# A change to a kernel

A Trainium2 kernel in Tile. Each change is traced through the code before it is run; then its result is given, and at the end why.

## The inputs

From the reference program:

~~~python
D_MODEL = 1024
BATCH = 1
SEQ = 256
DEPTH = 2
HEAD_DIM = 64
FOX_HEADS = 8
FOX_WIDTH = FOX_HEADS * HEAD_DIM
DIFF_HEADS = 4
DIFF_QK_WIDTH = DIFF_HEADS * 2 * HEAD_DIM
DIFF_V_DIM = 2 * HEAD_DIM
DIFF_V_WIDTH = DIFF_HEADS * DIFF_V_DIM
IN_SPLIT_SIZES = (FOX_WIDTH, FOX_WIDTH, FOX_WIDTH, FOX_HEADS, DIFF_QK_WIDTH, DIFF_QK_WIDTH, DIFF_V_WIDTH, D_MODEL, D_MODEL)
IN_SPLIT_POINTS = tuple(int(p) for p in np.cumsum(IN_SPLIT_SIZES)[:-1])
N_IN = int(sum(IN_SPLIT_SIZES))
FOX_V_OFFSET = 2 * FOX_WIDTH
DIFF_V_OFFSET = 3 * FOX_WIDTH + FOX_HEADS + 2 * DIFF_QK_WIDTH
BLOCK_Q = 128
REL_BUCKETS = 32
REL_MAX_DISTANCE = 128
FGATE_BIAS_INIT = 3.0
D_FF = 2816
N_EXPERTS = 8
TOP_K = 2
D_FF_EXPERT = 3584
LN_EPS = 1e-5
SUBLN_EPS = 1e-5
DEEPNORM_ALPHA = (2.0 * DEPTH) ** 0.25
DEEPNORM_BETA = (8.0 * DEPTH) ** -0.25
N_DENSE = (DEPTH + 1) // 2
N_MOE = DEPTH // 2
kernel_name = 'hybrid_fox_diffattn_deepnorm_moe'
~~~

The reference program's inputs, by name, type and shape:

~~~text
x: float32 [1, 256, 1024]
ln_in_g: float32 [1024]
ln_in_b: float32 [1024]
w_in: float32 [2, 1024, 5128]
b_fgate: float32 [2, 8]
lam_q1: float32 [2, 64]
lam_k1: float32 [2, 64]
lam_q2: float32 [2, 64]
lam_k2: float32 [2, 64]
subln_g: float32 [2, 128]
w_branch_fox: float32 [2, 512, 1024]
w_branch_diff: float32 [2, 512, 1024]
w_out: float32 [2, 1024, 1024]
ln_mix_g: float32 [2, 1024]
ln_mix_b: float32 [2, 1024]
rel_bias: float32 [32, 4]
w_ffn_gate_up: float32 [1, 1024, 5632]
w_ffn_down: float32 [1, 2816, 1024]
w_router: float32 [1, 1024, 8]
w_expert_gate_up: float32 [1, 8, 1024, 7168]
w_expert_down: float32 [1, 8, 3584, 1024]
ln_ffn_g: float32 [2, 1024]
ln_ffn_b: float32 [2, 1024]
~~~

## The kernel

This version passes the check below. Parts that the changes do not touch are left out, as marked.

~~~python
import math
from contextlib import ExitStack
import numpy as np
import concourse.bass as bass
from concourse import mybir
F32 = mybir.dt.float32
F32R = mybir.dt.float32r
BF = mybir.dt.bfloat16
I32 = mybir.dt.int32
AF = mybir.ActivationFunctionType
OP = mybir.AluOpType
AX = mybir.AxisListType.X
D = 1024
S = 256
DEPTH = 2
KT = D // 128
FOX = 512
D_FF = 2816
FK = D_FF // 128
NE = 8
FE = 3584
ALPHA = (2.0 * DEPTH) ** 0.25
EPS = 1e-5
# ... lines 24 to 30 stand in the diff
    n = np.maximum(dist, 0)
    large = 16 + (np.log(np.maximum(n, 1) / 16.0) / math.log(8.0) * 16.0).astype(np.int64)
    bucket = np.where(n < 16, n, np.minimum(large, 31))
# ... lines 34 to 40 stand in the diff
    rows[16:24, 3] = 1.0
    rows[24:32, 4] = 1.0
# ... lines 43 to 48 stand in the diff
        self.tc, self.nc, self.a = tc, tc.nc, a
        self.const = ctx.enter_context(tc.tile_pool(name="const", bufs=1))
        self.wp = ctx.enter_context(tc.tile_pool(name="wp", bufs=3))
        self.keep = ctx.enter_context(tc.tile_pool(name="keep", bufs=2))
        self.dram = ctx.enter_context(tc.tile_pool(name="scr", bufs=1, space=bass.MemoryType.DRAM))
        self.ps = ctx.enter_context(tc.tile_pool(name="ps", bufs=2, space=bass.MemoryType.PSUM))
        self.nraw, self.nw = 4, 3
    def bank(self, tag, bufs):
        return self.ps.tile([128, 512], F32, name=tag, tag=tag, bufs=bufs)
    def mm_bank(self):
        return self.bank("mm", 4)
    def tp_bank(self):
        return self.bank("tp", 2)
    def aux_bank(self):
        return self.bank("aux", 2)
    def mm(self, out, lhsT, rhs, start, stop):
        self.nc.tensor.matmul(out, lhsT, rhs, start=start, stop=stop)
    def gran(self, name, dt=F32):
        return self.wk.tile([128, 1024], dt, name=name, tag="g", bufs=self.ng)
    def hgran(self, name, dt=F32):
        return self.keep.tile([128, 1024], dt, name=name, tag="hT", bufs=4)
    def hrow(self, name, dt=F32):
        return self.keep.tile([128, D], dt, name=name, tag="h", bufs=4)
    def piece(self, src):
        nc = self.nc
        A, B = src.shape[1], src.shape[2]
        n = A * B
        raw = self.wp.tile([128, PW], F32, name="raw", tag="raw", bufs=self.nraw)
        nc.sync.dma_start(raw[:, :n].rearrange("p (a b) -> p a b", b=B), src)
        hi = self.wp.tile([128, PW], F32R, name="whi", tag="whi", bufs=self.nw)
        lo = self.wp.tile([128, PW], F32R, name="wlo", tag="wlo", bufs=self.nw)
        nc.scalar.activation(hi[:, :n], raw[:, :n], AF.Copy)
        nc.vector.tensor_sub(lo[:, :n], raw[:, :n], hi[:, :n].bitcast(F32))
        return (hi[:, :n].rearrange("p (a b) -> p a b", b=B),
                lo[:, :n].rearrange("p (a b) -> p a b", b=B))
    def tok(self, out, xT, k0, w, t, c0, c1, first, last):
        wh, wl = w
        n = wh.shape[1]
        xh, xl = xT
        for i in range(n):
            h = xh(k0 + i, t)
            self.mm(out, h, wh[:, i, c0:c1], first and i == 0, False)
            self.mm(out, h, wl[:, i, c0:c1], False, False)
            self.mm(out, xl(k0 + i, t), wh[:, i, c0:c1], False, last and i == n - 1)
    def feat(self, out, xT, k0, w, c0):
        wh, wl = w
# ... lines 95 to 101 left out
    def split(self, hi, lo, src):
        self.nc.scalar.activation(hi, src, AF.Copy)
        self.nc.vector.tensor_sub(lo, src, hi.bitcast(F32))
    def wide(self, name, gran):
        t = {}
        for part in "hl":
            for half in range(2):
                t[part, half] = gran(name + part + str(half), F32R)
        def get(part):
            def f(kt, tt):
                g = t[part, kt // 4]
                c = (kt % 4) * 256
                if tt is None:
                    return g[:, c:c + 256]
                return g[:, c + tt * 128:c + tt * 128 + 128]
            return f
        return t, (get("h"), get("l"))
    def put_T(self, t, src, kt0, tt):
# ... lines 120 to 122 left out
        half = kt0 // 4
# ... lines 124 to 130 left out
        nc.vector.tensor_scalar(yi, v.bitcast(I32), 1, None, op0=OP.logical_shift_right)
        nc.vector.tensor_scalar(yi, yi, -1, 0x5F3759DF, op0=OP.mult, op1=OP.add)
        for _ in range(3):
# ... lines 134 to 149 left out
    def layer_norm(self, r, gb):
# ... lines 151 to 157 left out
        nc.vector.tensor_scalar(ve, mv[:, 1:2], EPS, None, op0=OP.add)
        rstd = self.rsqrt(ve, 1)
        nc.vector.scalar_tensor_tensor(r, r, mv[:, 0:1], gb[0], op0=OP.subtract, op1=OP.mult)
        nc.vector.scalar_tensor_tensor(r, r, rstd, gb[1], op0=OP.mult, op1=OP.add)
        return r
    def setup(self):
        nc, a, c = self.nc, self.a, self.const
        pool = nc.gpsimd
        def pattern(name, shape, dt, base_val, cmp, fill, base, step, mult):
            x = c.tile(shape, dt, name=name)
            pool.memset(x, base_val)
            pool.affine_select(out=x, in_=x, compare_op=cmp, fill=fill, base=base,
                               pattern=[[step, shape[1]]], channel_multiplier=mult)
            return x
        self.ident = pattern("ident", [128, 128], F32, 0.0, OP.not_equal, 1.0, 0, -1, 1)
        anti = pattern("anti", [128, 128], F32, 0.0, OP.not_equal, 1.0, -127, 1, 1)
        self.uo = pattern("uo", [128, 256], F32, 1.0, OP.is_ge, 0.0, 0, 1, -1)
        mask = pattern("mask", [128, 128], F32, 0.0, OP.is_ge, BIG, 0, -1, 1)
        below = pattern("below", [128, 128], F32, 1.0, OP.is_gt, 0.0, 0, 1, -1)
        self.identb = c.tile([128, 128], BF, name="identb")
        nc.vector.tensor_copy(self.identb, self.ident)
        self.antir = c.tile([128, 128], F32R, name="antir")
        nc.vector.tensor_copy(self.antir, anti)
        self.maskb = c.tile([128, 128], BF, name="maskb")
        nc.vector.tensor_copy(self.maskb, mask)
        self.belowb = c.tile([128, 128], BF, name="belowb")
        nc.vector.tensor_copy(self.belowb, below)
        self.onesb = c.tile([128, 128], BF, name="onesb")
        pool.memset(self.onesb, 1.0)
# ... lines 187 to 192 stand in the diff
                           pattern=[[1, 8], [-1, 8]], channel_multiplier=0)
        self.lx = []
        for t in range(2):
# ... lines 196 to 202 stand in the diff
        rel = self.wk.tile([32, 4], F32, name="rel", bufs=1)
        nc.gpsimd.dma_start(rel, a["rel_bias"])
        hot = self.wk.tile([128, 512], F32, name="hot", tag="p", bufs=2)
        nc.gpsimd.dma_start(hot[:32, :384], a["c_band"][0:32])
        far = self.wk.tile([128, 512], F32, name="far", tag="p", bufs=2)
        nc.gpsimd.dma_start(far[:4, :384], a["c_band"][32:36])
        b = self.mm_bank()
        self.mm(b[:4, :384], rel, hot[:32, :384], True, True)
        band = self.wk.tile([128, 512], F32, name="band", tag="pT", bufs=2)
        nc.vector.tensor_add(band[:4, :384], b[:4, :384], far[:4, :384])
        scr = self.dram.tile([4, 384], F32, name="scr")
        nc.gpsimd.dma_start(scr, band[:4, :384])
# ... lines 215 to 222 stand in the diff
        nc, a = self.nc, self.a
        def bc(ap, n, name):
            x = self.wk.tile([128, n], F32, name=name, bufs=1)
            nc.gpsimd.dma_start(x, bass.AP(tensor=ap.tensor, offset=ap.offset, ap=[[0, 128], [1, n]]))
            return x
        lam_init = 0.8 - 0.6 * math.exp(-0.3 * l)
# ... lines 229 to 231 left out
        s2 = self.wk.tile([128, 2], F32, name="lam_s", bufs=1)
        for i in range(2):
            nc.vector.tensor_mul(lam4[2 * i], lam4[2 * i], lam4[2 * i + 1])
            nc.vector.tensor_reduce(s2[:, i:i + 1], lam4[2 * i], axis=AX, op=OP.add)
        nc.scalar.activation(s2, s2, AF.Exp)
        neg = self.wk.tile([128, 1], F32, name="lam_n", bufs=1)
        nc.vector.scalar_tensor_tensor(neg, s2[:, 1:2], -lam_init, s2[:, 0:1], op0=OP.add, op1=OP.subtract)
        nc.vector.tensor_scalar(sub, sub, 1.0 - lam_init, None, op0=OP.mult)
        return bf, neg, sub
    def forget(self, x):
# ... lines 242 to 245 left out
        nc.vector.scalar_tensor_tensor(e, x, -1.0, x, op0=OP.mult, op1=OP.min)
        nc.scalar.activation(e, e, AF.Exp)
        nc.vector.tensor_scalar(u, e, 1.0, None, op0=OP.add)
        nc.scalar.activation(ln, u, AF.Ln)
        nc.vector.tensor_scalar(w, u, -1.0, None, op0=OP.add)
        nc.vector.tensor_sub(w, e, w)
        nc.vector.reciprocal(c, u)
# ... lines 253 to 268 left out
        nc.vector.tensor_scalar(R, chf, r[:, 0:1], r[:, 2:3], op0=OP.mult, op1=OP.add)
        nc.vector.scalar_tensor_tensor(L, cl, r[:, 1:2], R, op0=OP.mult, op1=OP.add)
        nc.vector.tensor_scalar(R, chf, r[:, 3:4], r[:, 5:6], op0=OP.mult, op1=OP.add)
        nc.vector.scalar_tensor_tensor(R, cl, r[:, 4:5], R, op0=OP.mult, op1=OP.add)
        RA = []
        for b in range(2):
            x = self.hrow("cum_RA", F32R).rearrange("p (h k) -> p h k", k=256)
            nc.vector.tensor_tensor(x, R[:, None, :].to_broadcast([128, 4, 256]),
                                    r[:, 6 + 4 * b:10 + 4 * b, None].to_broadcast([128, 4, 256]), op=OP.mult)
            RA.append(x)
        return L, RA
    def softmax(self, b, n, w, tag):
# ... lines 281 to 283 left out
        nc.vector.tensor_reduce(m[:, :n], b3, axis=AX, op=OP.max, negate=True)
# ... lines 285 to 290 left out
    def blocks_T(self, p):
        b = self.tp_bank()
        for i in range(4):
            self.nc.tensor.transpose(b[:, i * 128:(i + 1) * 128], p[:, i * 128:(i + 1) * 128], self.ident)
        pT = self.wk.tile([128, 512], F32, name="pT", tag="pT", bufs=2)
        self.nc.scalar.activation(pT, b, AF.Copy)
        return pT
    def mixer(self, l, xT):
        nc, a, tc = self.nc, self.a, self.tc
        w = a["w_in"][l].rearrange("(k p) n -> p k n", p=128)
# ... lines 301 to 313 stand in the diff
            nc.vector.tensor_add(fg[:, t], vps[t, 1][:, 252:260], bf)
            nc.scalar.activation(v["f", t][:, 0:260], vps[t, 0][:, :260], AF.Copy)
            nc.scalar.activation(v["f", t][:, 260:512], vps[t, 1][:, :252], AF.Copy)
        qk = {}
        def proj(nm, c0, scale):
            qk[nm] = self.gran(nm)
            for i in range(2):
                wpc = self.piece(w[:, :, c0 + 256 * i:c0 + 256 * i + 256])
                b = self.mm_bank()
                for j in range(2):
                    self.feat(b[:, j * 256:(j + 1) * 256], xT, 0, wpc, j * 128)
                nc.scalar.activation(qk[nm][:, i * 512:(i + 1) * 512], b, AF.Copy, scale=scale)
# ... lines 326 to 330 left out
        for i in range(2):
            wpc = self.piece(w[:, 4 * i:4 * i + 4, C_DV:C_DV + 512])
            for t in range(2):
                if i == 0:
                    dps[t] = self.mm_bank()
                self.tok(dps[t], xT, 4 * i, wpc, t, 0, 512, i == 0, i == 1)
        for t in range(2):
            v["d", t] = self.wk.tile([128, 512], F32, name="dv", tag="v", bufs=4)
            nc.scalar.activation(v["d", t], dps[t], AF.Copy)
        proj("dq", C_DQ, 0.125)
        proj("dk", C_DK, 1.0)
        y = [self.gran(f"y{t}") for t in range(2)]
        for t in range(2):
            o = self.mm_bank()
# ... lines 345 to 372 left out
        for t in range(2):
            o = self.mm_bank()
            kw = 128 * (t + 1)
            for g, n in ([(0, 4)] if t == 0 else [(0, 2), (2, 2)]):
# ... lines 377 to 392 left out
                for i in range(n):
                    cs = slice(i * kw, (i + 1) * kw)
# ... lines 395 to 414 left out
        gate = {}
        for nm, c0 in (("a", C_GA), ("b", C_GB)):
            for half in range(2):
                gate[nm, half] = self.gran(f"gate{nm}")
        for i in range(4):
            for nm, c0 in (("a", C_GA), ("b", C_GB)):
                wpc = self.piece(w[:, :, c0 + 256 * i:c0 + 256 * i + 256])
# ... lines 422 to 432 left out
        for i in range(2):
            wpc = [self.piece(wb[j][:, :, 512 * i:512 * i + 512]) for j in range(2)]
            for jp in range(2):
                parts = []
# ... lines 437 to 446 left out
                cs = slice(jp * 512, jp * 512 + 512)
# ... lines 448 to 452 left out
    def residual(self, h, acc, t, gb):
        r = self.hrow("h")
        for hf in range(2):
            cs = slice(hf * 512, hf * 512 + 512)
            self.nc.vector.scalar_tensor_tensor(r[:, cs], h[:, cs], ALPHA, acc[hf], op0=OP.mult, op1=OP.add)
        return self.layer_norm(r, gb)
    def out_norm(self, h, xT, wsrc, nk, per, g, b, together):
        gb = self.gb_load(g, b)
        np_ = nk // per
        ps = {}
        hs = []
# ... lines 464 to 474 left out
        tt, hT = self.wide("hT", self.hgran)
        for t in range(2):
# ... lines 477 to 479 left out
            hs.append(hn)
            for q in range(2):
                self.put_T(tt, hn[:, q * 512:(q + 1) * 512], 4 * q, t)
        return hs, hT
    def ffn(self, xT):
# ... lines 485 to 487 left out
        for i in range(11):
            if i % 2 == 0:
                for part in "hl":
                    hg[part, i // 2] = self.gran("hf" + part, F32R)
            b = []
            for c0 in (256 * i, D_FF + 256 * i):
                wpc = self.piece(w[:, :, c0:c0 + 256])
                bk = self.mm_bank()
                for j in range(2):
                    self.feat(bk[:, j * 256:(j + 1) * 256], xT, 0, wpc, j * 128)
                b.append(bk)
            s = self.wk.tile([128, 512], F32, name="silu", tag="p", bufs=2)
            nc.scalar.activation(s, b[0], AF.Silu)
            nc.vector.tensor_mul(s, s, b[1])
            cs = slice((i % 2) * 512, (i % 2) * 512 + 512)
            self.split(hg["h", i // 2][:, cs], hg["l", i // 2][:, cs], s)
        def get(part):
            def f(kt, t):
                c = (kt % 4) * 256 + t * 128
# ... lines 507 to 519 stand in the diff
            cs = slice(kt * 8, kt * 8 + 8)
            xh, xl = xT[0](kt, None), xT[1](kt, None)
# ... lines 522 to 744 stand in the diff
            self.wk = ctx.enter_context(self.tc.tile_pool(name="dense", bufs=2))
            h, hT = self.dense(stop)
# ... lines 747 to 753 stand in the diff
        nc, a = self.nc, self.a
        x = a["x"][0]
        xs = []
        for t in range(2):
            r = self.hrow("h")
            nc.sync.dma_start(r, x[t * 128:(t + 1) * 128, :])
            xs.append(r)
# ... lines 761 to 764 left out
        tt, hT = self.wide("hT", self.hgran)
        for t in range(2):
            hn = self.layer_norm(xs[t], gb)
            h.append(hn)
# ... lines 769 to 771 left out
        for l in range(DEPTH):
            mT, wo = self.mixer(l, hT)
            h, hT = self.out_norm(h, mT, wo, KT, 2, a["ln_mix_g"][l], a["ln_mix_b"][l], 1)
            if stop == ("mix", l):
                return h, hT
            if l == 0:
                fT = self.ffn(hT)
                wd = a["w_ffn_down"][0].rearrange("(k p) n -> p k n", p=128)
                h, hT = self.out_norm(h, fT, wd, FK, 2, a["ln_ffn_g"][l], a["ln_ffn_b"][l], 8)
                if stop == ("ffn", l):
                    return h, hT
        return h, hT
_INS = ["x", "ln_in_g", "ln_in_b", "w_in", "b_fgate", "lam_q1", "lam_k1", "lam_q2", "lam_k2", "subln_g",
        "w_branch_fox", "w_branch_diff", "w_out", "ln_mix_g", "ln_mix_b", "rel_bias",
        "w_ffn_gate_up", "w_ffn_down", "w_router", "w_expert_gate_up", "w_expert_down",
        "ln_ffn_g", "ln_ffn_b"]
def kernel(**inputs):
# ... lines 789 to 793 left out
    band, rows = constants()
# ... lines 795 to 803 left out
~~~

## The check

Each version is built for the chip and then run in the instruction-level simulator with its race detector on. The run must end, and the outputs must be finite and agree with the reference within bounds. A version can fail by a data race, a semaphore race, a deadlock, NaN or inf, wrong values, a read of memory that it has not written, or a refusal by the build. The simulator fills memory that was never written with NaN and refuses most reads of bytes that still belong to an earlier tile. Tile gives a tile its slot at its first write; tiles of one tag take their slots in the order in which the code first writes them, while other ready work may be reordered; a deadlock over slots is found when the kernel is built. The race detector takes semaphore waits and drains, with what follows from them, as order. Queue order serves between TensorE's matmuls and transposes, except in the row-tile case below; on another engine it does not order a compute instruction's write after an earlier compute instruction's read, whatever the distance. It also counts as data races, when nothing orders them, two engines on one PSUM bank and 32-partition quadrant, reads included; two matmuls from different row tiles of one tiling mode into one bank and quadrant; and two Pool instructions in which different Q7 cores both read or both write the same 16 partitions, the cores being counted from each operand's start partition. A wait on an engine's compute instruction covers its earlier compute instructions. Most reads of SBUF or PSUM bytes last written under another tensor's name are refused, padding included.

## Change 1, to the kernel above

~~~diff
--- before.py
+++ after.py
@@ -24,7 +24,7 @@
 BIG = -1e30
 C_FQ, C_FK, C_FV, C_FG = 0, 512, 1024, 1536
 C_DQ, C_DK, C_DV, C_GA, C_GB = 1544, 2056, 2568, 3080, 4104
-PW = 2080
+PW = 2048
 def constants():
     j = np.arange(384)
     dist = 255 - j
@@ -34,7 +34,7 @@
     band = np.zeros((36, 384), np.float32)
     band[bucket, j] = (dist >= 0).astype(np.float32)
     band[32:36] = np.where(dist >= 0, 0.0, BIG).astype(np.float32)
-    rows = np.zeros((128, 14), np.float32)
+    rows = np.zeros((128, 30), np.float32)
     rows[0:8, 0] = 1.0
     rows[8:16, 1] = 1.0
     rows[16:32, 2] = -1.0
@@ -43,6 +43,8 @@
     rows[0:16, 5] = 1.0
     for r in range(32):
         rows[r, 6 + (r % 2) * 4 + (r % 8) // 2] = 1.0
+    rows[:, 14:22] = [7, 6, 5, 4, 3, 2, 1, 1e5]
+    rows[:, 22:30] = [128, 192, 128, 128, 128, 128, 64, 64]
     return band, rows
 class Body:
     def __init__(self, ctx, tc, a):
@@ -187,6 +189,9 @@
         self.iota = c.tile([128, 128], F32, name="iota")
         pool.iota(self.iota, pattern=[[1, 128]], base=0, channel_multiplier=0,
                   allow_small_or_imprecise_dtypes=True)
+        self.iota2 = c.tile([128, 128], F32, name="iota2")
+        pool.iota(self.iota2, pattern=[[0, 2], [1, 64]], base=0, channel_multiplier=0,
+                  allow_small_or_imprecise_dtypes=True)
         self.tri8 = c.tile([128, 8, 8], F32, name="tri8")
         pool.memset(self.tri8, 1.0)
         pool.affine_select(out=self.tri8, in_=self.tri8, compare_op=OP.is_gt, fill=0.0, base=0,
@@ -196,7 +201,7 @@
             x = c.tile([128, 128], F32, name=f"lx{t}")
             pool.memset(x, 0.0)
             self.lx.append(x)
-        self.rows = c.tile([128, 14], F32, name="rows")
+        self.rows = c.tile([128, 30], F32, name="rows")
         nc.gpsimd.dma_start(self.rows, a["c_rows"])
     def setup_bias(self):
         nc, a, c = self.nc, self.a, self.const
@@ -215,8 +220,8 @@
         full = self.gran("biasf")
         nc.gpsimd.dma_start(full.rearrange("p (h k) -> p h k", k=256),
                             bass.AP(tensor=scr.tensor, offset=scr.offset, ap=[[1, 128], [384, 4], [1, 256]]))
-        hi = c.tile([128, 4, 256], F32R, name="bias_h")
-        lo = c.tile([128, 4, 256], F32R, name="bias_l")
+        hi = self.wk.tile([128, 4, 256], F32R, name="bias_h", bufs=1)
+        lo = self.wk.tile([128, 4, 256], F32R, name="bias_l", bufs=1)
         self.split(hi.rearrange("p h k -> p (h k)"), lo.rearrange("p h k -> p (h k)"), full)
         self.bias = (hi, lo)
     def mixer_small(self, l):
@@ -301,13 +306,13 @@
         bf, lamn, sub = self.mixer_small(l)
         vps = {}
         v = {}
-        for i in range(2):
-            wpc = self.piece(w[:, 4 * i:4 * i + 4, C_FV:C_FV + 520])
+        for i, k0 in enumerate((0, 3, 6)):
+            wpc = self.piece(w[:, k0:min(k0 + 3, KT), C_FV:C_FV + 520])
             for t in range(2):
                 for hf in range(2):
                     if i == 0:
                         vps[t, hf] = self.mm_bank()
-                    self.tok(vps[t, hf][:, :260], xT, 4 * i, wpc, t, hf * 260, hf * 260 + 260, i == 0, i == 1)
+                    self.tok(vps[t, hf][:, :260], xT, k0, wpc, t, hf * 260, hf * 260 + 260, i == 0, i == 2)
         fg = self.wk.tile([128, 2, 8], F32, name="fg", bufs=1)
         for t in range(2):
             v["f", t] = self.wk.tile([128, 512], F32, name="fv", tag="v", bufs=4)
@@ -507,13 +512,16 @@
                 return hg[part, kt // 4][:, c:c + 128]
             return f
         return get("h"), get("l")
-    def route(self, xT):
+    def route(self, xT, h):
         nc, a = self.nc, self.a
-        wr = self.wk.tile([128, 64], F32, name="wr", bufs=1)
+        V = nc.vector
+        def small(name, shape, dt=F32):
+            return self.wk.tile(shape, dt, name=name, bufs=1)
+        wr = small("wr", [128, 64])
         nc.gpsimd.dma_start(wr.rearrange("p (k e) -> p k e", e=8),
                             a["w_router"][0].rearrange("(k p) e -> p k e", p=128))
-        wh = self.wk.tile([128, 64], F32R, name="wrh", bufs=1)
-        wl = self.wk.tile([128, 64], F32R, name="wrl", bufs=1)
+        wh = small("wrh", [128, 64], F32R)
+        wl = small("wrl", [128, 64], F32R)
         self.split(wh, wl, wr)
         b = self.mm_bank()
         for kt in range(KT):
@@ -522,223 +530,360 @@
             self.mm(b[:8, :256], wl[:, cs], xh, kt == 0, False)
             self.mm(b[:8, :256], wh[:, cs], xh, False, False)
             self.mm(b[:8, :256], wh[:, cs], xl, False, kt == KT - 1)
-        lgT = self.wk.tile([8, 256], F32, name="lgT", bufs=1)
-        nc.vector.tensor_copy(lgT, b[:8, :256])
+        lgT = small("lgT", [8, 256])
+        V.tensor_copy(lgT, b[:8, :256])
         tb = self.tp_bank()
         for t in range(2):
             nc.tensor.transpose(tb[:, t * 8:t * 8 + 8], lgT[:, t * 128:(t + 1) * 128], self.ident[:8, :8])
-        lg = self.wk.tile([128, 2, 8], F32, name="lg", bufs=1)
-        nc.vector.tensor_copy(lg.rearrange("p t e -> p (t e)"), tb[:, 0:16])
-        eq = self.wk.tile([128, 2, 64], F32, name="rk_eq", bufs=1)
-        gt = self.wk.tile([128, 2, 64], F32, name="rk_gt", bufs=1)
+        lg = small("lg", [128, 2, 8])
+        V.tensor_copy(lg.rearrange("p t e -> p (t e)"), tb[:, 0:16])
+        eq = small("rk_eq", [128, 2, 64])
+        gt = small("rk_gt", [128, 2, 64])
         for t in range(2):
             lj = lg[:, t, None, :].to_broadcast([128, 8, 8])
             le = lg[:, t, :, None].to_broadcast([128, 8, 8])
-            nc.vector.tensor_tensor(eq[:, t].rearrange("p (e j) -> p e j", j=8), lj, le, op=OP.is_equal)
-            nc.vector.tensor_tensor(gt[:, t].rearrange("p (e j) -> p e j", j=8), lj, le, op=OP.is_gt)
-        nc.vector.tensor_tensor(eq, eq, self.tri8.rearrange("p e j -> p (e j)")[:, None, :].to_broadcast([128, 2, 64]),
-                                op=OP.mult)
-        nc.vector.tensor_add(gt, gt, eq)
-        rank = self.wk.tile([128, 16], F32, name="rank", bufs=1)
-        nc.vector.tensor_reduce(rank, gt.rearrange("p t (e j) -> p (t e) j", j=8), axis=AX, op=OP.add)
-        sel = self.wk.tile([128, 2, 8], F32, name="sel", bufs=1)
-        selb = self.wk.tile([128, 16], BF, name="selb", bufs=1)
-        nc.vector.tensor_scalar(selb, rank, 2.0, None, op0=OP.is_lt)
-        nc.vector.tensor_scalar(sel.rearrange("p t e -> p (t e)"), rank, 2.0, None, op0=OP.is_lt)
+            V.tensor_tensor(eq[:, t].rearrange("p (e j) -> p e j", j=8), lj, le, op=OP.is_equal)
+            V.tensor_tensor(gt[:, t].rearrange("p (e j) -> p e j", j=8), lj, le, op=OP.is_gt)
+        V.tensor_tensor(eq, eq, self.tri8.rearrange("p e j -> p (e j)")[:, None, :].to_broadcast([128, 2, 64]),
+                        op=OP.mult)
+        V.tensor_add(gt, gt, eq)
+        rank = small("rank", [128, 16])
+        V.tensor_reduce(rank, gt.rearrange("p t (e j) -> p (t e) j", j=8), axis=AX, op=OP.add)
+        sel = small("sel", [128, 16])
+        selb = small("selb", [128, 16], BF)
+        V.tensor_scalar(selb, rank, 2.0, None, op0=OP.is_lt)
+        V.tensor_scalar(sel, rank, 2.0, None, op0=OP.is_lt)
         pb = self.tp_bank()
         self.mm(pb[:, 0:8], self.belowb, selb[:, 0:8], True, True)
         self.mm(pb[:, 8:16], self.belowb, selb[:, 8:16], True, False)
         self.mm(pb[:, 8:16], self.onesb, selb[:, 0:8], False, True)
         self.mm(pb[:, 16:24], self.onesb, selb[:, 0:8], True, False)
         self.mm(pb[:, 16:24], self.onesb, selb[:, 8:16], False, True)
-        posm = self.wk.tile([128, 2, 8], F32, name="posm", bufs=1)
-        nc.vector.scalar_tensor_tensor(posm.rearrange("p t e -> p (t e)"), pb[:, 0:16], 1.0,
-                                       sel.rearrange("p t e -> p (t e)"), op0=OP.add, op1=OP.mult)
-        nc.vector.tensor_scalar(posm.rearrange("p t e -> p (t e)"), posm.rearrange("p t e -> p (t e)"), -1.0, None,
-                                op0=OP.add)
-        cm = self.wk.tile([128, 1], F32, name="cmax", bufs=1)
-        nc.vector.tensor_reduce(cm, pb[:, 16:24], axis=AX, op=OP.max)
-        cnt = self.wk.tile([128, 1], I32, name="cnt", bufs=1)
-        nc.vector.tensor_copy(cnt, cm)
-        hot = []
-        for t in range(2):
-            x = self.gran(f"hot{t}", F32R)
-            for q in range(4):
-                nc.vector.tensor_tensor(x[:, q * 256:(q + 1) * 256].rearrange("p (e s) -> p e s", s=128),
-                                        self.iota[:, None, :].to_broadcast([128, 2, 128]),
-                                        posm[:, t, 2 * q:2 * q + 2, None].to_broadcast([128, 2, 128]), op=OP.is_equal)
-            hot.append(x)
-        m = self.wk.tile([128, 2], F32, name="rt_m", bufs=1)
-        nc.vector.tensor_reduce(m, lg, axis=AX, op=OP.max, negate=True)
-        comb = self.wk.tile([128, 2, 8], F32, name="comb", bufs=1)
+        posm = small("posm", [128, 16])
+        V.scalar_tensor_tensor(posm, pb[:, 0:16], 1.0, sel, op0=OP.add, op1=OP.mult)
+        V.tensor_scalar(posm, posm, -1.0, None, op0=OP.add)
+        hot = [self.wk.tile([128, 9, 128], F32, name=f"hot{t}", bufs=1) for t in range(2)]
+        for t in range(2):
+            V.tensor_scalar(hot[t][:, 0], self.iota, posm[:, 8 * t + 7:8 * t + 8], None, op0=OP.is_equal)
+        yield hot
+        m = small("rt_m", [128, 2])
+        V.tensor_reduce(m, lg, axis=AX, op=OP.max, negate=True)
+        comb = small("comb", [128, 2, 8])
         for t in range(2):
             nc.scalar.activation(comb[:, t], lg[:, t], AF.Exp, bias=m[:, t:t + 1])
-        nc.vector.tensor_mul(comb, comb, sel)
-        s = self.wk.tile([128, 2], F32, name="rt_s", bufs=1)
-        nc.vector.tensor_reduce(s, comb, axis=AX, op=OP.add)
-        nc.vector.reciprocal(s, s)
-        nc.vector.tensor_tensor(comb, comb, s[:, :, None].to_broadcast([128, 2, 8]), op=OP.mult)
-        return hot, comb, posm, cnt
+        V.tensor_mul(comb.rearrange("p t e -> p (t e)"), comb.rearrange("p t e -> p (t e)"), sel)
+        s = small("rt_s", [128, 2])
+        V.tensor_reduce(s, comb, axis=AX, op=OP.add)
+        V.reciprocal(s, s)
+        V.tensor_tensor(comb, comb, s[:, :, None].to_broadcast([128, 2, 8]), op=OP.mult)
+        cnt = small("cnt", [128, 8])
+        V.tensor_copy(cnt, pb[:, 16:24])
+        key = small("key", [128, 8])
+        V.scalar_tensor_tensor(key, cnt, 8.0, self.rows[:, 14:22], op0=OP.mult, op1=OP.add)
+        cmp = small("cmp", [128, 8, 8])
+        V.tensor_tensor(cmp, key[:, None, :].to_broadcast([128, 8, 8]),
+                        key[:, :, None].to_broadcast([128, 8, 8]), op=OP.is_gt)
+        place = small("place", [128, 8])
+        V.tensor_reduce(place, cmp, axis=AX, op=OP.add)
+        at = small("at", [128, 8, 8])
+        V.tensor_tensor(at, self.iota[:, 0:8, None].to_broadcast([128, 8, 8]),
+                        place[:, None, :].to_broadcast([128, 8, 8]), op=OP.is_equal)
+        def by_place(name, src):
+            x = small("bp_t", [128, 8, 8])
+            V.tensor_tensor(x, at, src[:, None, :].to_broadcast([128, 8, 8]), op=OP.mult)
+            y = small(name, [128, 8])
+            V.tensor_reduce(y, x, axis=AX, op=OP.add)
+            return y
+        eid = by_place("eid", self.iota[:, 0:8])
+        eidi = small("eidi", [128, 8], I32)
+        V.tensor_copy(eidi, eid)
+        pos = [by_place(f"pos{t}", posm[:, 8 * t:8 * t + 8]) for t in range(2)]
+        gates = [by_place(f"gate{t}", comb[:, t]) for t in range(2)]
+        cnts = by_place("cnts", cnt)
+        over = small("over", [128, 8])
+        V.tensor_sub(over, cnts, self.rows[:, 22:30])
+        overi = small("overi", [128, 8], I32)
+        V.tensor_copy(overi, over)
+        mx = small("omax", [128, 1])
+        V.tensor_reduce(mx, over, axis=AX, op=OP.max)
+        mxi = small("omaxi", [128, 1], I32)
+        V.tensor_copy(mxi, mx)
+        far = small("far", [128, 2])
+        for t in range(2):
+            V.tensor_scalar(far[:, t:t + 1], pos[t][:, 1:2], -128.0, None, op0=OP.add)
+            for r in range(1, 6):
+                V.tensor_scalar(hot[t][:, r], self.iota, pos[t][:, r:r + 1], None, op0=OP.is_equal)
+            for r in range(6, 8):
+                V.tensor_scalar(hot[t][:, r], self.iota2, pos[t][:, r:r + 1], None, op0=OP.is_equal)
+            V.tensor_scalar(hot[t][:, 8], self.iota2, far[:, t:t + 1], None, op0=OP.is_equal)
+        yield eidi, pos, gates, overi, mxi
+    def gather(self, h, hot, idx, packed):
+        w = 64 if packed else 128
+        if packed:
+            x = self.hgran("xp", F32R).rearrange("p (k s) -> p k s", s=128)
+        else:
+            x = [self.hgran("x" + p, F32R) for p in "hl"]
+        for q in range(2):
+            bk = self.mm_bank()
+            for i in range(4):
+                kt = 4 * q + i
+                for t in range(2):
+                    self.mm(bk[:, i * w:(i + 1) * w], h[t][:, kt * 128:(kt + 1) * 128], hot[t][:, idx, :w],
+                            t == 0, t == 1)
+            if packed:
+                ks = slice(4 * q, 4 * q + 4)
+                self.split(x[:, ks, 0:64], x[:, ks, 64:128], bk[:, :256].rearrange("p (k s) -> p k s", s=64))
+            else:
+                cs = slice(q * 512, q * 512 + 512)
+                self.split(x[0][:, cs], x[1][:, cs], bk)
+        if packed:
+            return lambda kt: x[:, kt]
+        return [lambda kt, _, g=g: g[:, kt * 128:(kt + 1) * 128] for g in x]
+    def tile_mm(self, out, packed, x, k0, w, c0, first, last):
+        if not packed:
+            return self.tok(out, x, k0, w, 0, c0, c0 + 512, first, last)
+        n = w[0].shape[1]
+        for i in range(n):
+            for j, part in enumerate(w):
+                self.mm(out, x(k0 + i), part[:, i, c0:c0 + 512], first and i + j == 0, last and i == n - 1 and j == 1)
+    def hidden(self, bks, packed):
+        nc = self.nc
+        if not packed:
+            s = self.wk.tile([128, 512], F32, name="silu", tag="silu", bufs=4)
+            nc.scalar.activation(s, bks[0], AF.Silu)
+            nc.vector.tensor_mul(s, s, bks[1])
+            tb = self.tp_bank()
+            for i in range(4):
+                nc.tensor.transpose(tb[:, i * 128:(i + 1) * 128], s[:, i * 128:(i + 1) * 128], self.ident)
+            h = [self.wk.tile([128, 512], F32R, name="eh", tag="eh", bufs=self.neh) for _ in range(2)]
+            self.split(h[0], h[1], tb)
+            return h
+        sums = []
+        for i in range(2):
+            s = self.wk.tile([64, 512], F32, name="fold", tag="silu", bufs=4)
+            nc.scalar.activation(s, bks[i][64:128], AF.Copy)
+            nc.vector.tensor_add(s, s, bks[i][0:64])
+            sums.append(s)
+        g, u = sums
+        nc.scalar.activation(g, g, AF.Silu)
+        nc.vector.tensor_mul(g, g, u)
+        tb = self.tp_bank()
+        for i in range(4):
+            nc.tensor.transpose(tb[:, i * 64:(i + 1) * 64], g[:, i * 128:(i + 1) * 128], self.ident[:64, :64])
+        h = self.wk.tile([128, 512], F32R, name="eh", tag="eh", bufs=self.neh).rearrange("p (k s) -> p k s", s=128)
+        self.split(h[:, :, 0:64], h[:, :, 64:128], tb[:, :256].rearrange("p (k s) -> p k s", s=64))
+        return h
+    def job(self, wg, wd, tiles, gates, place, hot, acc):
+        nc = self.nc
+        hid = [[] for _ in tiles]
+        dn = {}
+        def up(c):
+            bks = [[] for _ in tiles]
+            for c0 in (512 * c, FE + 512 * c):
+                for i in range(2):
+                    wpc = self.piece(wg(i, c0))
+                    for n, (packed, x, _) in enumerate(tiles):
+                        if i == 0:
+                            bks[n].append(self.mm_bank())
+                        self.tile_mm(bks[n][-1], packed, x(), 4 * i, wpc, 0, i == 0, i == 1)
+                    if i == 0:
+                        yield
+                if c0 < FE:
+                    yield
+            for n, (packed, _, _) in enumerate(tiles):
+                hid[n].append(self.hidden(bks[n], packed))
+            yield
+        def down(i):
+            wpc = self.piece(wd(i))
+            for n, (packed, _, _) in enumerate(tiles):
+                hs = hid[n]
+                if packed:
+                    x = lambda kt: hs[kt // 4][:, kt % 4]
+                else:
+                    x = [lambda kt, _, p=p: hs[kt // 4][p][:, (kt % 4) * 128:(kt % 4) * 128 + 128] for p in range(2)]
+                for hf in range(2):
+                    if i == 0:
+                        dn[n, hf] = self.aux_bank() if n == 0 else self.mm_bank()
+                    self.tile_mm(dn[n, hf], packed, x, 2 * i, wpc, hf * 512, i == 0, i == 13)
+            yield
+        def end():
+            backs, ys = [], []
+            for n, (packed, _, idx) in enumerate(tiles):
+                tb = self.tp_bank()
+                for t in range(2):
+                    nc.tensor.transpose(tb[:, t * 128:(t + 1) * 128], hot[t][:, idx], self.ident)
+                back = self.wk.tile([128, 256], F32R, name="back", bufs=2)
+                nc.scalar.activation(back, tb[:, :256], AF.Copy)
+                backs.append(back)
+                for hf in range(2):
+                    y = [self.wk.tile([128, 512], F32R, name="eh", tag="eh", bufs=self.neh) for _ in range(2)]
+                    self.split(y[0], y[1], dn[n, hf])
+                    ys.append(y)
+            last = 2 * len(tiles) - 1
+            for hf in range(2):
+                for t in range(2):
+                    bk = self.mm_bank()
+                    k = 0
+                    for n in range(len(tiles)):
+                        for part in ys[2 * n + hf]:
+                            self.mm(bk, backs[n][:, t * 128:(t + 1) * 128], part, k == 0, k == last)
+                            k += 1
+                    cs = slice(hf * 512, hf * 512 + 512)
+                    nc.vector.scalar_tensor_tensor(acc[t][:, cs], bk, gates()[t][:, place:place + 1], acc[t][:, cs],
+                                                   op0=OP.mult, op1=OP.add)
+            yield
+        def ups():
+            for c in range(7):
+                yield from up(c)
+        def downs():
+            for i in range(14):
+                yield from down(i)
+            yield from end()
+        return ups(), downs()
     def moe(self, h, xT, g, b):
         nc, a, tc = self.nc, self.a, self.tc
-        hot, comb, posm, cnt = self.route(xT)
         gb = self.gb_load(g, b)
-        parts = []
+        wg = a["w_expert_gate_up"][0]
+        wd = a["w_expert_down"][0]
+        def weights(e):
+            if isinstance(e, int):
+                sg, sd = wg[e], wd[e]
+                sg = sg.rearrange("(k p) n -> p k n", p=128)
+                sd = sd.rearrange("(k p) n -> p k n", p=128)
+            else:
+                sg = wg[bass.ds(e, 1)].rearrange("o (k p) n -> p (o k) n", p=128)
+                sd = wd[bass.ds(e, 1)].rearrange("o (k p) n -> p (o k) n", p=128)
+            return (lambda i, c0: sg[:, 4 * i:4 * i + 4, c0:c0 + 512]), (lambda i: sd[:, 2 * i:2 * i + 2, :])
+        def lazy(idx, packed):
+            box = []
+            def get():
+                if not box:
+                    box.append(self.gather(h, hot, idx, packed))
+                return box[0]
+            return packed, get, idx
+        routing = self.route(xT, h)
+        hot = next(routing)
+        first = lazy(0, False)
+        first[1]()
         acc = []
         for t in range(2):
-            hh = self.gran(f"hh{t}", F32R)
-            hl = self.gran(f"hl{t}", F32R)
-            self.split(hh, hl, h[t])
-            parts.append((hh, hl))
             y = self.hrow(f"acc{t}")
             nc.vector.tensor_scalar(y, h[t], ALPHA, None, op0=OP.mult)
             acc.append(y)
-        wg = a["w_expert_gate_up"][0]
-        wd = a["w_expert_down"][0]
-        for e in range(NE):
-            if e % 2 == 0:
-                xt = {}
-                for part in "hl":
-                    for half in range(2):
-                        xt[part, half] = self.hgran(f"x{part}{half}", F32R)
-                for kp in range(4):
-                    bk = self.mm_bank()
-                    for i in range(2):
-                        kt = 2 * kp + i
-                        n = 0
-                        for t in range(2):
-                            for part in parts[t]:
-                                self.mm(bk[:, i * 256:(i + 1) * 256], part[:, kt * 128:(kt + 1) * 128],
-                                        hot[t][:, e * 128:(e + 2) * 128], n == 0, n == 3)
-                                n += 1
-                    cs = slice((kp % 2) * 512, (kp % 2) * 512 + 512)
-                    self.split(xt["h", kp // 2][:, cs], xt["l", kp // 2][:, cs], bk)
-            off = (e % 2) * 128
-            xg = [(lambda kt, _, part=part: xt[part, kt // 4][:, (kt % 4) * 256 + off:(kt % 4) * 256 + off + 128])
-                  for part in "hl"]
-            wge = wg[e].rearrange("(k p) n -> p k n", p=128)
-            hT = {}
-            for c in range(7):
-                bks = []
-                for c0 in (512 * c, FE + 512 * c):
-                    bk = self.mm_bank()
-                    for i in range(2):
-                        wpc = self.piece(wge[:, 4 * i:4 * i + 4, c0:c0 + 512])
-                        self.tok(bk, xg, 4 * i, wpc, 0, 0, 512, i == 0, i == 1)
-                    bks.append(bk)
-                s = self.wk.tile([128, 512], F32, name="silu", tag="p", bufs=2)
-                nc.scalar.activation(s, bks[0], AF.Silu)
-                nc.vector.tensor_mul(s, s, bks[1])
-                tb = self.tp_bank()
-                for i in range(4):
-                    nc.tensor.transpose(tb[:, i * 128:(i + 1) * 128], s[:, i * 128:(i + 1) * 128], self.ident)
-                for part in "hl":
-                    hT[part, c] = self.wk.tile([128, 512], F32R, name="eh" + part, tag="eh", bufs=14)
-                self.split(hT["h", c], hT["l", c], tb)
-            wde = wd[e].rearrange("(k p) n -> p k n", p=128)
-            dn = [self.aux_bank() for _ in range(2)]
-            hget = [(lambda kt, _, part=part: hT[part, kt // 4][:, (kt % 4) * 128:(kt % 4) * 128 + 128])
-                    for part in "hl"]
-            for i in range(14):
-                wpc = self.piece(wde[:, 2 * i:2 * i + 2, :])
-                for hf in range(2):
-                    self.tok(dn[hf], hget, 2 * i, wpc, 0, hf * 512, hf * 512 + 512, i == 0, i == 13)
-            tb = self.tp_bank()
-            for t in range(2):
-                nc.tensor.transpose(tb[:, t * 128:(t + 1) * 128],
-                                    hot[t][:, e * 128:(e + 1) * 128].bitcast(F32), self.ident)
-            back = self.wk.tile([128, 256], F32R, name="back", tag="back", bufs=2)
-            nc.scalar.activation(back, tb[:, :256], AF.Copy)
-            yh = self.gran("yh", F32R)
-            yl = self.gran("yl", F32R)
-            for hf in range(2):
-                cs = slice(hf * 512, hf * 512 + 512)
-                self.split(yh[:, cs], yl[:, cs], dn[hf])
-            for t in range(2):
-                for hf in range(2):
-                    cs = slice(hf * 512, hf * 512 + 512)
-                    bk = self.mm_bank()
-                    self.mm(bk, back[:, t * 128:(t + 1) * 128], yh[:, cs], True, False)
-                    self.mm(bk, back[:, t * 128:(t + 1) * 128], yl[:, cs], False, True)
-                    nc.vector.scalar_tensor_tensor(acc[t][:, cs], bk, comb[:, t, e:e + 1], acc[t][:, cs],
-                                                   op0=OP.mult, op1=OP.add)
-        self.overflow(h, posm, comb, cnt, acc)
+        late = {}
+        up0, dn0 = self.job(*weights(NE - 1), [first], lambda: late["gates"], 0, hot, acc)
+        next(up0)
+        eidi, pos, gates, overi, mxi = next(routing)
+        late["gates"] = gates
+        for _ in up0:
+            pass
+        for _ in dn0:
+            pass
+        eid = {}
+        def make(place, tiles):
+            eid[place] = nc.sync.value_load(eidi[0:1, place:place + 1], min_val=0, max_val=NE - 1)
+            return self.job(*weights(eid[place]), tiles, lambda: gates, place, hot, acc)
+        for place in (2, 3, 4, 5):
+            for part in make(place, [lazy(place, False)]):
+                for _ in part:
+                    pass
+        big = make(1, [lazy(1, False), lazy(8, True)])
+        s1 = make(6, [lazy(6, True)])
+        s2 = make(7, [lazy(7, True)])
+        def merge(x, y, nx, ny):
+            i = j = 0
+            while i < nx or j < ny:
+                if j >= ny or (i < nx and i * ny <= j * nx):
+                    next(x)
+                    i += 1
+                else:
+                    next(y)
+                    j += 1
+            for _ in x:
+                pass
+            for _ in y:
+                pass
+        both = (z for part in s1 for z in part)
+        merge(big[0], both, 28, 43)
+        merge(big[1], s2[0], 15, 28)
+        for _ in s2[1]:
+            pass
+        self.overflow(h, hot, pos, gates, overi, mxi, weights, eid, acc)
         for t in range(2):
             o = self.layer_norm(acc[t], gb)
             nc.sync.dma_start(a["out"][t * 128:(t + 1) * 128, :], o)
-    def overflow(self, h, posm, comb, cnt, acc):
-        nc, a, tc = self.nc, self.a, self.tc
-        n = nc.values_load(cnt[0:1, 0:1], min_val=0, max_val=S) if hasattr(nc, "values_load") else None
-        with tc.If(n > 128):
-            with tc.For_i(0, NE, 1) as ev:
-                col = self.wk.tile([128, 2], F32, name="o_col", bufs=1)
-                cw = self.wk.tile([128, 2], F32, name="o_cw", bufs=1)
+    def overflow(self, h, hots, pos, gates, overi, mxi, weights, eid, acc):
+        nc, tc = self.nc, self.tc
+        n = nc.values_load(mxi[0:1, 0:1], min_val=-S, max_val=S)
+        with tc.If(n > 0):
+            for place, base in ((0, 128), (1, 192), (2, 128), (3, 128), (6, 64), (7, 64)):
+                more = nc.values_load(overi[0:1, place:place + 1], min_val=-S, max_val=S)
+                with tc.If(more > 0):
+                    self.rest(h, pos, gates, weights(NE - 1 if place == 0 else eid[place]), place, base, acc)
+    def rest(self, h, pos, gates, w, place, base, acc):
+        nc = self.nc
+        wg, wd = w
+        col = self.wk.tile([128, 2], F32, name="o_col", bufs=1)
+        hot = []
+        hb = self.tp_bank()
+        for t in range(2):
+            nc.vector.tensor_scalar(col[:, t:t + 1], pos[t][:, place:place + 1], -float(base), None, op0=OP.add)
+            x = self.wk.tile([128, 512], F32, name="o_hot", tag="eh", bufs=self.neh)
+            nc.vector.tensor_scalar(x[:, :128], self.iota, col[:, t:t + 1], None, op0=OP.is_equal)
+            nc.tensor.transpose(hb[:, t * 128:(t + 1) * 128], x[:, :128], self.ident)
+            hot.append(x)
+        back = self.wk.tile([128, 256], F32, name="o_back", tag="back", bufs=2)
+        nc.vector.tensor_copy(back, hb[:, :256])
+        xT = self.hgran("o_xT")
+        for q in range(2):
+            bk = self.mm_bank()
+            for i in range(4):
+                kt = 4 * q + i
                 for t in range(2):
-                    nc.vector.tensor_copy(col[:, t:t + 1], posm[:, t, bass.ds(ev, 1)])
-                    nc.vector.tensor_copy(cw[:, t:t + 1], comb[:, t, bass.ds(ev, 1)])
-                nc.vector.tensor_scalar(col, col, -128.0, None, op0=OP.add)
-                hot = []
-                hb = self.tp_bank()
-                for t in range(2):
-                    x = self.wk.tile([128, 512], F32, name="o_hot", tag="p", bufs=2)
-                    nc.vector.tensor_scalar(x[:, :128], self.iota, col[:, t:t + 1], None, op0=OP.is_equal)
-                    nc.tensor.transpose(hb[:, t * 128:(t + 1) * 128], x[:, :128], self.ident)
-                    hot.append(x)
-                back = self.wk.tile([128, 256], F32, name="o_back", tag="back", bufs=2)
-                nc.vector.tensor_copy(back[:, :256], hb[:, :256])
-                xT = self.hgran("o_xT")
-                for q in range(2):
-                    bk = self.mm_bank()
-                    for i in range(4):
-                        kt = 4 * q + i
-                        for t in range(2):
-                            self.mm(bk[:, i * 128:(i + 1) * 128], h[t][:, kt * 128:(kt + 1) * 128], hot[t][:, :128],
-                                    t == 0, t == 1)
-                    nc.scalar.activation(xT[:, q * 512:(q + 1) * 512], bk, AF.Copy)
-                wge = a["w_expert_gate_up"][0][bass.ds(ev, 1)].rearrange("o (k p) n -> p (o k) n", p=128)
-                wde = a["w_expert_down"][0][bass.ds(ev, 1)].rearrange("o (k p) n -> p (o k) n", p=128)
-                hT = []
-                for c in range(7):
-                    bks = []
-                    for c0 in (512 * c, FE + 512 * c):
-                        bk = self.mm_bank()
-                        for i in range(2):
-                            raw = self.wp.tile([128, PW], F32, name="raw", tag="raw", bufs=self.nraw)
-                            w3 = raw[:, :2048].rearrange("p (a b) -> p a b", b=512)
-                            nc.sync.dma_start(w3, wge[:, 4 * i:4 * i + 4, c0:c0 + 512])
-                            for k in range(4):
-                                kt = 4 * i + k
-                                self.mm(bk, xT[:, kt * 128:(kt + 1) * 128], w3[:, k], kt == 0, kt == KT - 1)
-                        bks.append(bk)
-                    s = self.wk.tile([128, 512], F32, name="silu", tag="p", bufs=2)
-                    nc.scalar.activation(s, bks[0], AF.Silu)
-                    nc.vector.tensor_mul(s, s, bks[1])
-                    tb = self.tp_bank()
-                    for i in range(4):
-                        nc.tensor.transpose(tb[:, i * 128:(i + 1) * 128], s[:, i * 128:(i + 1) * 128], self.ident)
-                    x = self.wk.tile([128, 512], F32, name="o_h", tag="eh", bufs=14)
-                    nc.scalar.activation(x, tb, AF.Copy)
-                    hT.append(x)
-                dn = [self.aux_bank() for _ in range(2)]
-                for i in range(14):
+                    self.mm(bk[:, i * 128:(i + 1) * 128], h[t][:, kt * 128:(kt + 1) * 128], hot[t][:, :128],
+                            t == 0, t == 1)
+            nc.scalar.activation(xT[:, q * 512:(q + 1) * 512], bk, AF.Copy)
+        hT = []
+        for c in range(7):
+            bks = []
+            for c0 in (512 * c, FE + 512 * c):
+                bk = self.mm_bank()
+                for i in range(2):
                     raw = self.wp.tile([128, PW], F32, name="raw", tag="raw", bufs=self.nraw)
-                    w3 = raw[:, :2048].rearrange("p (a b) -> p a b", b=1024)
-                    nc.sync.dma_start(w3, wde[:, 2 * i:2 * i + 2, :])
-                    for k in range(2):
-                        kt = 2 * i + k
-                        for hf in range(2):
-                            self.mm(dn[hf], hT[kt // 4][:, (kt % 4) * 128:(kt % 4) * 128 + 128],
-                                    w3[:, k, hf * 512:hf * 512 + 512], kt == 0, kt == 27)
-                y = self.gran("o_y")
+                    w3 = raw[:, :2048].rearrange("p (a b) -> p a b", b=512)
+                    nc.sync.dma_start(w3, wg(i, c0))
+                    for k in range(4):
+                        kt = 4 * i + k
+                        self.mm(bk, xT[:, kt * 128:(kt + 1) * 128], w3[:, k], kt == 0, kt == KT - 1)
+                bks.append(bk)
+            s = self.wk.tile([128, 512], F32, name="silu", tag="silu", bufs=4)
+            nc.scalar.activation(s, bks[0], AF.Silu)
+            nc.vector.tensor_mul(s, s, bks[1])
+            tb = self.tp_bank()
+            for i in range(4):
+                nc.tensor.transpose(tb[:, i * 128:(i + 1) * 128], s[:, i * 128:(i + 1) * 128], self.ident)
+            x = self.wk.tile([128, 512], F32, name="o_h", tag="eh", bufs=self.neh)
+            nc.scalar.activation(x, tb, AF.Copy)
+            hT.append(x)
+        dn = [self.aux_bank() for _ in range(2)]
+        for i in range(14):
+            raw = self.wp.tile([128, PW], F32, name="raw", tag="raw", bufs=self.nraw)
+            w3 = raw[:, :2048].rearrange("p (a b) -> p a b", b=1024)
+            nc.sync.dma_start(w3, wd(i))
+            for k in range(2):
+                kt = 2 * i + k
                 for hf in range(2):
-                    nc.scalar.activation(y[:, hf * 512:hf * 512 + 512], dn[hf], AF.Copy)
-                for t in range(2):
-                    for hf in range(2):
-                        cs = slice(hf * 512, hf * 512 + 512)
-                        bk = self.mm_bank()
-                        self.mm(bk, back[:, t * 128:(t + 1) * 128], y[:, cs], True, True)
-                        nc.vector.scalar_tensor_tensor(acc[t][:, cs], bk, cw[:, t:t + 1], acc[t][:, cs],
-                                                       op0=OP.mult, op1=OP.add)
+                    self.mm(dn[hf], hT[kt // 4][:, (kt % 4) * 128:(kt % 4) * 128 + 128],
+                            w3[:, k, hf * 512:hf * 512 + 512], kt == 0, kt == 27)
+        for hf in range(2):
+            cs = slice(hf * 512, hf * 512 + 512)
+            y = self.wk.tile([128, 512], F32, name="o_y", tag="eh", bufs=self.neh)
+            nc.scalar.activation(y, dn[hf], AF.Copy)
+            for t in range(2):
+                bk = self.mm_bank()
+                self.mm(bk, back[:, t * 128:(t + 1) * 128], y, True, True)
+                nc.vector.scalar_tensor_tensor(acc[t][:, cs], bk, gates[t][:, place:place + 1], acc[t][:, cs],
+                                               op0=OP.mult, op1=OP.add)
     def run(self, stop=None):
         with ExitStack() as ctx:
             self.ng = 11
@@ -747,7 +892,7 @@
         if stop is not None:
             return h
         with ExitStack() as ctx:
-            self.ng = 8
+            self.neh = 28
             self.wk = ctx.enter_context(self.tc.tile_pool(name="experts", bufs=2))
             self.moe(h, hT, self.a["ln_ffn_g"][1], self.a["ln_ffn_b"][1])
     def dense(self, stop):
~~~

### Trace

**1. The hunks, in order.**
- `PW` 2080 → 2048: the `raw`, `whi` and `wlo` tiles become 8192 bytes per partition.
- `rows` has 30 columns; 14:22 hold sort keys and 22:30 capacities.
- `iota2` (0..63 twice) is new in the constants.
- `bias_h` and `bias_l` move from the constant pool to `wk`.
- The `C_FV` projection loads K in pieces 3, 3, 2.
- `route` is a generator with two yields. It adds `key`, `place`, `at`, `pos*`, `gate*`, `overi`, `omaxi` and `hot` [128, 9, 128].
- `gather`, `tile_mm`, `hidden` and `job` are new. They use tags `hT` (4), `eh` (28), `silu` (4) and `back` (2), and banks `mm` (4), `tp` (2) and `aux` (2).
- `moe` orders experts by place and merges generators; `overflow`/`rest` are per place.
- `self.ng = 8` gives way to `self.neh = 28`.

**2. Piece sizes.** The `C_FV` piece is 3·520 = 1560 elements, then 2·520 = 1040. An expert up piece is 4·512 = 2048 and a down piece 2·1024 = 2048. All fit 2048. With k0 = 0, 3, 6, `first` holds at i == 0 and `last` at i == 2. K tiles 0..7 are covered once.

**3. Ranking.** `cmp[e, j] = key[j] > key[e]`, summed over j, gives the place of expert e. The key 8·cnt + (7..1) has no ties, and 1e5 puts expert 7 at place 0, as the job on `NE - 1` expects. `by_place` multiplies by a one-hot and reduces over e, so values stay exact. An unselected token has position −1, or −129 in `far`, and never matches.

**4. Capacity.** Do places 4 and 5 need an overflow case? Place 4 above 128 would need 4·129 = 516 selections out of 512. Place 1 has 128 + 64 slots, hence base 192; places 6 and 7 have 64. The list in `overflow` is complete.

**5. Packed arithmetic.** `x[:, kt]` has the hi part in columns 0:64 and lo in 64:128. Output rows 0:64 and 64:128 are therefore partial sums. `hidden` copies rows 64:128 into `s`, then adds rows 0:64 with one PSUM operand. The two reads of the bank are ordered through `s`. At the end `iota2` repeats the one-hot in both halves, so the return matmul adds them. The values are right.

**6. New names and first writers.** `late["gates"]` is set before `dn0` is drained. `hot[t][:, 0]` is written before the first gather, rows 1..8 before the second yield, and all precede their readers. `bp_t` has one slot and is reused one call after another. The build's names separate tags, as the `lam4` tiles made by `bc` need.

**7. Space.** Against the old expert phase: `eh` +28 KiB, `g` −32, `silu` in place of `p` +4, `hot` +9, pieces about −1.25, bias −8, `iota2` +0.5, small tiles about +1. The net is near +1 KiB. The remaining total needs unseen lines such as `gb_load`, so no sum is formed.

**8. `hT` and `eh` slots in the merge.** `big` has two unpacked gather tiles and one packed, and `s1` one more: 4 of 4. For `eh`, `big` keeps 14 + 7 = 21 and `s1` 7: 28 of 28. The `y` tiles of `s1` come after its 14 down steps, whose matmuls free its 7. This closes.

**9. `mm` banks in the merge.** Are four banks enough for two interleaved up-projections? A chunk in `up` has four steps:
- step 1 writes the gate bank of each tile;
- step 2 continues it;
- step 3 writes the up bank of each tile;
- step 4 finishes and `hidden` reads all of them, which frees them.

`big` has two tiles, so it takes 2 banks at step 1 and 2 more at step 3. `s1` takes 1 and 1. The counts passed to `merge`, 28 and 43, match 7·4 and 28 + 14 + 1.

**10. The first trips by hand.** `merge` takes x when `i * ny <= j * nx`, so x number m runs at j = ceil(43(m−1)/28).
- x1: G0, G1 held (2). The gather banks inside are transient.
- y1, y2: `s1` gate held (3).
- x2, y3: `s1` up held (4). y4: `s1` hidden frees two (2).
- x3 (j = 4): U0, U1 held (4).
- y5: `s1` gate of chunk 1 finds no bank. x4 needs no new `mm` bank and can go ahead as ready work, and its `hidden` frees four. `whi`/`wlo` have three slots; y5's piece pins one, so x4's piece has room. No cycle here.

**11. A middle trip.** Continue after x4, four banks free again.
- y5, y6, y7: `s1` chunk 1 holds two.
- x5 (j = 7): G0, G1 of `big` chunk 1, four held.
- y8: `s1` hidden frees two. x6 runs at j = 8.
- y9: `s1` chunk 2 gate, three held. y10 continues it.
- x7 (43·6/28 = 9.2, so j = 10): `big` chunk 1 step 3. U0 takes the fourth bank. U1 needs a fifth.

Who can free one? G0, G1 and U0 are read last by `hidden` at x8. There `hidden(bks[0])` needs only G0 and U0, one unpacked tile.

**12. Correction to step 11.** G0 and U0 belong to tile n = 0, so the cycle must be tested per tile. `hidden(bks[0])` needs U0 complete, meaning `i == 1` of x8 for tile 0. That matmul writes an existing bank and does not need U1. Its weight piece is x8's; x7's piece stays pinned by tile 1's unissued matmuls, leaving two `whi`/`wlo` slots. Between x7 and x8 stand y11 (j = 11, 43·7/28 = 10.75), whose piece comes first in the tag order. y11's first matmul writes `s1`'s up bank, which must follow U1, so y11's piece is pinned as well. x8's piece takes the third slot. Raw tiles are freed by the split. Tile 0's x8 matmuls can then run if the scheduler reaches past the blocked ones, and tile 0's `hidden` frees G0 and U0. U1 then gets a bank and y11 the other. So this point is tight but is a cycle only if reordering cannot reach that far.

**13. Other `mm` points.** x_{4c+3} falls at j = 4, 10, 16, 22, 28, 34, 40. At 10 and 22 `s1` holds a gate alone; from 28 on it is in its down phase on `aux`. For x15 (j = 22) the next is x16 at ceil(23.04) = 24, so both y23 and y24 stand between. Pieces pinned: x15 by U1, y23 by the up bank behind U1, y24 by that same up bank. That is all three `whi`/`wlo` slots. x16's piece needs a fourth, in tag order after y24's.

Now the holders: G0, U0, G1 of `big` wait for x16's weights; `s1`'s gate waits for its up bank in `hidden`. U1 waits for one of these four banks. x16's weights wait for a piece that waits for U1. The cycle is closed, and no other ready work frees an `mm` bank.

**14. Second merge, briefly.** `big` down holds 2 `aux` and 2 `mm`; `s2` needs up to two `mm`. That fits.

**15. Weighing.** Routing, packing and slots of `eh` hold up. The cycle at x15 spans `mm` (4) and `whi`/`wlo` (3), follows from the fixed first-write order, and would be found while slots are assigned at the build. The space total is a lesser risk. The forecast is a deadlock.

Verdict before the run: it deadlocks (chance of passing: 12 in 100).

### Result

The version deadlocked.

~~~text
DeadlockException: Deadlock detected!
Tile mm_11614 (needed by I-11615, InstMatmult from kernel.py::67) is waiting for a slot of tag 'mm' (without tag= or offset=, a tile's tag is its name) of pool 'ps' (bufs=4); all of that tag's slots are held by mm_11473, mm_11486, mm_11586, mm_11599.
Tile whi_11724 (needed by I-11726, InstActivation from kernel.py::82) is waiting for a slot of tag 'whi' (without tag= or offset=, a tile's tag is its name) of pool 'wp' (bufs=3); all of that tag's slots are held by whi_11610, whi_11625, whi_11709.
Tile raw_11805 (needed by I-11806, InstDMACopy from kernel.py::79) is waiting for a slot of tag 'raw' (without tag= or offset=, a tile's tag is its name) of pool 'wp' (bufs=4); all of that tag's slots are held by raw_11722, raw_11750, raw_11764, raw_11779.
If the tiles on a line above must be live at the same time, raise bufs= for their tag or give some of them another tag.
  line 944, in kernel: with _tile.TileContext(nc) as tc:
~~~

## Trying a fix

The mm line shows a full tag. Counting instructions puts its holders at G0, G1 (mm_11473, mm_11486) and U0, U1 (mm_11586, mm_11599) of x13 and x15, and mm_11614 at y23, the up bank of `s1`. Step 13 has the place, but not the holders: y24's first `fold` frees the gate bank, so U1 gets one, and x16's piece fits. y24's second `fold` needs mm_11614. Both folds and x16's `silu` tile share `tag="silu"`, so x16's `hidden`, which would free G0 and U0, stands behind that fold in first-write order. The whi and raw lines are the queue behind this. The shared tag in `hidden` sets it off. A repair can let tile 0's `silu` precede another job's `fold`; separate tags do so without changing the merge.

~~~diff
--- before.py
+++ after.py
@@ -650,5 +650,5 @@
         nc = self.nc
         if not packed:
-            s = self.wk.tile([128, 512], F32, name="silu", tag="silu", bufs=4)
+            s = self.wk.tile([128, 512], F32, name="silu", tag="silu", bufs=2)
             nc.scalar.activation(s, bks[0], AF.Silu)
             nc.vector.tensor_mul(s, s, bks[1])
@@ -661,5 +661,5 @@
         sums = []
         for i in range(2):
-            s = self.wk.tile([64, 512], F32, name="fold", tag="silu", bufs=4)
+            s = self.wk.tile([64, 512], F32, name="fold", tag="fold", bufs=2)
             nc.scalar.activation(s, bks[i][64:128], AF.Copy)
             nc.vector.tensor_add(s, s, bks[i][0:64])
@@ -857,5 +857,5 @@
                         self.mm(bk, xT[:, kt * 128:(kt + 1) * 128], w3[:, k], kt == 0, kt == KT - 1)
                 bks.append(bk)
-            s = self.wk.tile([128, 512], F32, name="silu", tag="silu", bufs=4)
+            s = self.wk.tile([128, 512], F32, name="silu", tag="silu", bufs=2)
             nc.scalar.activation(s, bks[0], AF.Silu)
             nc.vector.tensor_mul(s, s, bks[1])
~~~

x16's unpacked `silu` no longer waits for y24's fold, so G0 and U0 are freed and mm_11614 gets a bank. The `tp` and `eh` order delays only the transposes and the split that follow. Two slots per tag keep the space at 8 KiB: one packed `hidden` needs two folds, an unpacked one needs one tile. The other trips and the second merge fit by hand count. What remains is a fault hidden until now, such as space or the overflow code; a pass is likelier. Chance of passing: 70 in 100.

The patched version passed the check.

The run confirms the cause and the forecast; the patched version was not run on a chip. The patch cures the fault: packed folds no longer stand in one first-write order with `silu` tiles. The merge counts stay 28 and 43, and 15 and 28. Given up is the shared pool of four: each kind now has two slots, which leaves less room for folds of two jobs at once. The `bufs=2` in `rest` only matches the tag; no run tested it alone.

## Why change 1 failed

Tiles of one tag are first written in code order, whichever job they belong to, so sharing a tag also ties jobs together. That rule decides the case. The `silu` link comes from it, since the message names only `mm`, `whi` and `raw`. Before the change the code wrote each expert to its end before the next, so no other job's tile could stand between an expert's up banks and its `silu`.

The build stops while the instructions are being ordered, so no program exists and nothing reaches a chip.

The trace in hindsight. The verdict before the run was right. Step 13 decided it and found the right place, x15 with y23 and y24 before x16, but closed the cycle through the wrong links.

Step 13: "`s1`'s gate waits for its up bank in `hidden`" is false: the first `fold` reads only the gate bank and frees it. So "U1 waits for one of these four banks" is false too: U1 is a holder, and the waiting bank is `s1`'s up. "x16's piece needs a fourth" is false: that piece got and released its slot, and the waiting `whi` tile belongs to x17. "x15 by U1" is false as well: U1 had its bank, and x15's piece is not among the holders. So "`big` wait for x16's weights" is false, and step 15 is wrong to let the cycle span `whi`/`wlo`: the wait on `whi` follows from the cycle and is no link of it. "x16's weights wait for a piece that waits for U1" and "no other ready work frees an `mm` bank" are false too: x16's piece had its slot, and y24's first `fold` was ready and freed the gate bank. The missing link is the `silu` order.

Step 12's doubt at x7 is settled: the build got past it. Step 7 formed no total and step 6 leaned on left-out lines; the patched version, with the same space in all, passed. It also ran the second merge with 15 and 28, so step 14's "That fits" holds.

To carry over. When two generators that share pool tags are interleaved at a finer grain, write out the code order at every meeting point and check each tag's first-write order (here `silu`) together with which slots of other tags (here PSUM banks) can be freed only after a tile that comes later in that order.
